# Start-up of the block: input loads, first RMS norm and transposes by token halves, and the first three weight products split across those halves

A Trainium2 kernel in Tile, reviewed for correctness before it was run.

## The reference

~~~python
import jax, jax.numpy as jnp
from jax import lax
import numpy as np
D_MODEL = 1024
BATCH = 1
SEQ = 512
DEPTH = 1
CHUNK = 64
SSM_INNER = 1024
SSM_HEAD_DIM = 64
SSM_HEADS = SSM_INNER // SSM_HEAD_DIM
SSM_GROUPS = 2
SSM_STATE = 128
SSM_CONV = 4
SSM_CONV_DIM = SSM_INNER + 2 * SSM_GROUPS * SSM_STATE
LRU_WIDTH = 1024
LRU_BLOCKS = 16
LRU_BLOCK = LRU_WIDTH // LRU_BLOCKS
LRU_CONV = 4
LRU_C = 8.0
FFN_DIM = 3072
FFN_CONV = 3
N_BRANCHES = 2
RMS_EPS = 1e-6
IN_SPLITS = (
    SSM_INNER,
    SSM_INNER + SSM_CONV_DIM,
    SSM_INNER + SSM_CONV_DIM + SSM_HEADS,
    SSM_INNER + SSM_CONV_DIM + SSM_HEADS + LRU_WIDTH,
    SSM_INNER + SSM_CONV_DIM + SSM_HEADS + 2 * LRU_WIDTH,
)
N_IN = SSM_INNER + SSM_CONV_DIM + SSM_HEADS + 2 * LRU_WIDTH + N_BRANCHES * D_MODEL
kernel_name = "hybrid_ssd_rglru_gated_merge_convffn"
def rmsnorm(x, w):
    xf = x.astype(jnp.float32)
    y = xf * lax.rsqrt(jnp.mean(xf * xf, axis=-1, keepdims=True) + RMS_EPS)
    return (y * w.astype(jnp.float32)).astype(x.dtype)
def causal_dwconv(x, w, b):
    k = w.shape[0]
    out = lax.conv_general_dilated(
        x, w[:, None, :].astype(x.dtype), window_strides=(1,), padding=[(k - 1, 0)],
        dimension_numbers=("NWC", "WIO", "NWC"), feature_group_count=x.shape[-1])
    return out + b
def ssd_chunked(xh, dt, a, bm, cm):
    b, s = xh.shape[:2]
    c = s // CHUNK
    e = SSM_HEADS // SSM_GROUPS
    x = xh.reshape(b, c, CHUNK, SSM_GROUPS, e, SSM_HEAD_DIM)
    dtc = dt.reshape(b, c, CHUNK, SSM_GROUPS, e)
    bc = bm.reshape(b, c, CHUNK, SSM_GROUPS, SSM_STATE)
    cc = cm.reshape(b, c, CHUNK, SSM_GROUPS, SSM_STATE)
    a_dt = (dtc * a.reshape(SSM_GROUPS, e)).transpose(0, 3, 4, 1, 2)
    a_cs = jnp.cumsum(a_dt, axis=-1)
    xdt = x * dtc[..., None]
    causal = jnp.tril(jnp.ones((CHUNK, CHUNK), dtype=bool))
    seg = a_cs[..., :, None] - a_cs[..., None, :]
    decay = jnp.exp(jnp.where(causal, seg, -jnp.inf))
    cb = jnp.einsum("bclgn,bcsgn->bgcls", cc, bc)
    y_diag = jnp.einsum("bgcls,bgecls,bcsgep->bclgep", cb, decay, xdt)
    decay_states = jnp.exp(a_cs[..., -1:] - a_cs)
    states = jnp.einsum("bclgn,bgecl,bclgep->cbgepn", bc, decay_states, xdt)
    chunk_decay = jnp.exp(a_cs[..., -1]).transpose(3, 0, 1, 2)
    def step(h, inp):
        st, dec = inp
        return h * dec[..., None, None] + st, h
    h0 = jnp.zeros(states.shape[1:], states.dtype)
    _, prev = lax.scan(step, h0, (states, chunk_decay))
    y_off = jnp.einsum("bclgn,cbgepn,bgecl->bclgep", cc, prev, jnp.exp(a_cs))
    return (y_diag + y_off).reshape(b, s, SSM_HEADS, SSM_HEAD_DIM)
def ssd_mixer(u_z, u_xbc, u_dt, conv_w, conv_b, dt_bias, a_log, d_skip, norm_w):
    b, s = u_z.shape[:2]
    xbc = jax.nn.silu(causal_dwconv(u_xbc, conv_w, conv_b)).astype(jnp.float32)
    xs, bm, cm = jnp.split(xbc, [SSM_INNER, SSM_INNER + SSM_GROUPS * SSM_STATE], axis=-1)
    dt = jax.nn.softplus(u_dt.astype(jnp.float32) + dt_bias.astype(jnp.float32))
    a = -jnp.exp(a_log.astype(jnp.float32))
    xh = xs.reshape(b, s, SSM_HEADS, SSM_HEAD_DIM)
    y = ssd_chunked(xh, dt, a,
                    bm.reshape(b, s, SSM_GROUPS, SSM_STATE),
                    cm.reshape(b, s, SSM_GROUPS, SSM_STATE))
    y = y + d_skip.astype(jnp.float32)[:, None] * xh
    yg = (y.reshape(b, s, SSM_INNER) * jax.nn.silu(u_z.astype(jnp.float32)))
    yg = yg.reshape(b, s, SSM_GROUPS, SSM_INNER // SSM_GROUPS)
    yg = yg * lax.rsqrt(jnp.mean(yg * yg, axis=-1, keepdims=True) + RMS_EPS)
    yg = yg.reshape(b, s, SSM_INNER) * norm_w.astype(jnp.float32)
    return yg.astype(u_z.dtype)
def rglru_mixer(u_y, u_x, conv_w, conv_b, wr, br, wi, bi, lam):
    b, s = u_x.shape[:2]
    gate = jax.nn.gelu(u_y, approximate=True)
    xc = causal_dwconv(u_x, conv_w, conv_b)
    xb = xc.reshape(b, s, LRU_BLOCKS, LRU_BLOCK)
    r = jax.nn.sigmoid(jnp.einsum("bshi,hij->bshj", xb, wr) + br).reshape(b, s, LRU_WIDTH)
    i = jax.nn.sigmoid(jnp.einsum("bshi,hij->bshj", xb, wi) + bi).reshape(b, s, LRU_WIDTH)
    log_a = -LRU_C * r.astype(jnp.float32) * jax.nn.softplus(-lam.astype(jnp.float32))
    a = jnp.exp(log_a)
    mult = jnp.sqrt(-jnp.expm1(2.0 * log_a))
    bx = mult * i.astype(jnp.float32) * xc.astype(jnp.float32)
    def combine(lhs, rhs):
        a1, b1 = lhs
        a2, b2 = rhs
        return a1 * a2, a2 * b1 + b2
    _, h = lax.associative_scan(combine, (a, bx), axis=1)
    return (h.astype(u_x.dtype) * gate)
def setup_inputs(seed: int = 0) -> dict:
    key = jax.random.key(seed)
    ks = jax.random.split(key, 32)
    L = DEPTH
    f32 = jnp.float32
    def nrm(k, shape, scale):
        return jax.random.normal(k, shape, f32) * scale
    def gain(k, shape):
        return 1.0 + 0.05 * jax.random.normal(k, shape, f32)
    dt0 = jnp.exp(jax.random.uniform(ks[8], (L, SSM_HEADS), f32, np.log(1e-3), np.log(1e-1)))
    a_c = jax.random.uniform(ks[16], (L, LRU_WIDTH), f32, 0.9, 0.999)
    a0 = a_c ** (1.0 / LRU_C)
    return {
        "x": nrm(ks[0], (BATCH, SEQ, D_MODEL), 1.0),
        "mix_pre_norm": gain(ks[1], (L, D_MODEL)),
        "mix_post_norm": gain(ks[2], (L, D_MODEL)),
        "w_in": nrm(ks[3], (L, D_MODEL, N_IN), D_MODEL ** -0.5),
        "ssm_conv_w": nrm(ks[4], (L, SSM_CONV, SSM_CONV_DIM), SSM_CONV ** -0.5),
        "ssm_conv_b": nrm(ks[5], (L, SSM_CONV_DIM), 0.02),
        "ssm_dt_bias": dt0 + jnp.log(-jnp.expm1(-dt0)),
        "ssm_a_log": jnp.log(jax.random.uniform(ks[6], (L, SSM_HEADS), f32, 1.0, 16.0)),
        "ssm_d": 1.0 + 0.1 * jax.random.normal(ks[7], (L, SSM_HEADS), f32),
        "ssm_norm": gain(ks[9], (L, SSM_INNER)),
        "w_proj_ssm": nrm(ks[10], (L, SSM_INNER, D_MODEL), SSM_INNER ** -0.5),
        "lru_conv_w": nrm(ks[11], (L, LRU_CONV, LRU_WIDTH), LRU_CONV ** -0.5),
        "lru_conv_b": nrm(ks[12], (L, LRU_WIDTH), 0.02),
        "lru_wr": nrm(ks[13], (L, LRU_BLOCKS, LRU_BLOCK, LRU_BLOCK), LRU_BLOCK ** -0.5),
        "lru_br": nrm(ks[14], (L, LRU_BLOCKS, LRU_BLOCK), 0.02),
        "lru_wi": nrm(ks[15], (L, LRU_BLOCKS, LRU_BLOCK, LRU_BLOCK), LRU_BLOCK ** -0.5),
        "lru_bi": nrm(ks[17], (L, LRU_BLOCKS, LRU_BLOCK), 0.02),
        "lru_lambda": jnp.log(a0) - jnp.log1p(-a0),
        "w_proj_lru": nrm(ks[18], (L, LRU_WIDTH, D_MODEL), LRU_WIDTH ** -0.5),
        "gate_b": nrm(ks[19], (L, N_BRANCHES, D_MODEL), 0.02),
        "w_out": nrm(ks[20], (L, D_MODEL, D_MODEL), D_MODEL ** -0.5),
        "ffn_pre_norm": gain(ks[21], (L, D_MODEL)),
        "ffn_post_norm": gain(ks[22], (L, D_MODEL)),
        "w_ffn_up": nrm(ks[23], (L, D_MODEL, 2 * FFN_DIM), D_MODEL ** -0.5),
        "ffn_conv_w": nrm(ks[24], (L, FFN_CONV, 2 * FFN_DIM), FFN_CONV ** -0.5),
        "ffn_conv_b": nrm(ks[25], (L, 2 * FFN_DIM), 0.02),
        "w_ffn_down": nrm(ks[26], (L, FFN_DIM, D_MODEL), FFN_DIM ** -0.5),
    }
def reference(x, mix_pre_norm, mix_post_norm, w_in, ssm_conv_w, ssm_conv_b, ssm_dt_bias,
              ssm_a_log, ssm_d, ssm_norm, w_proj_ssm, lru_conv_w, lru_conv_b, lru_wr, lru_br,
              lru_wi, lru_bi, lru_lambda, w_proj_lru, gate_b, w_out, ffn_pre_norm,
              ffn_post_norm, w_ffn_up, ffn_conv_w, ffn_conv_b, w_ffn_down):
    b, s, _ = x.shape
    for l in range(DEPTH):
        h = rmsnorm(x, mix_pre_norm[l])
        u = h @ w_in[l]
        u_z, u_xbc, u_dt, u_ly, u_lx, u_g = jnp.split(u, list(IN_SPLITS), axis=-1)
        y_a = ssd_mixer(u_z, u_xbc, u_dt, ssm_conv_w[l], ssm_conv_b[l], ssm_dt_bias[l],
                        ssm_a_log[l], ssm_d[l], ssm_norm[l])
        y_b = rglru_mixer(u_ly, u_lx, lru_conv_w[l], lru_conv_b[l], lru_wr[l], lru_br[l],
                          lru_wi[l], lru_bi[l], lru_lambda[l])
        g = jax.nn.sigmoid(u_g.reshape(b, s, N_BRANCHES, D_MODEL) + gate_b[l])
        merged = g[:, :, 0, :] * (y_a @ w_proj_ssm[l]) + g[:, :, 1, :] * (y_b @ w_proj_lru[l])
        x = x + rmsnorm(merged @ w_out[l], mix_post_norm[l])
        h = rmsnorm(x, ffn_pre_norm[l])
        up = causal_dwconv(h @ w_ffn_up[l], ffn_conv_w[l], ffn_conv_b[l])
        f_gate, f_val = jnp.split(up, 2, axis=-1)
        f = (jax.nn.gelu(f_gate, approximate=True) * f_val) @ w_ffn_down[l]
        x = x + rmsnorm(f, ffn_post_norm[l])
    return x
_drawn_inputs = setup_inputs
def setup_inputs(seed=0):
    import zlib
    import numpy as np
    out = dict(_drawn_inputs(seed))
    spreads = {}
    factors = {'lru_br': 40.59, 'lru_bi': 26.916, 'gate_b': 8.0, 'ffn_conv_b': 3.349}
    for name, (base, spread) in spreads.items():
        noise = np.random.default_rng([zlib.crc32(name.encode()), seed]).standard_normal(out[name].shape)
        drawn = base * np.exp(spread * noise) if base else spread * noise
        out[name] = __import__('jax').numpy.asarray(drawn.astype(out[name].dtype))
    for name, factor in factors.items():
        out[name] = (out[name] * factor).astype(out[name].dtype)
    return out
~~~

## The kernel before

This version passed the check below.

~~~python
from contextlib import ExitStack
import concourse.bass as bass
import concourse.tile as tile
from concourse import mybir
from concourse._compat import with_exitstack
from concourse.masks import make_identity
F32 = mybir.dt.float32
F32R = mybir.dt.float32r
I32 = mybir.dt.int32
AF = mybir.ActivationFunctionType
ALU = mybir.AluOpType
P = 128
D = 1024
S = 512
KT = D // P
TT = S // P
HEADS = 16
HD = 64
FF = 3072
NF = FF // P
EPS = 1e-6
DT_SLAB = 1
C_SCW, C_SCB = 0, 48
C_LCW, C_LCB = 60, 92
C_BR, C_BI, C_GB = 100, 108, 116
C_LAM = 132
C_FCW, C_FCB = 140, 284
C_PRE, C_SSM, C_PRE2 = 332, 340, 348
N_PC = 356
R_POST, R_POST2, R_HEAD = 0, D, 2 * D
N_ROW = 2 * D + 48
class InOrder:
    def __init__(self, tc, engine):
        self.tc, self.engine, self.on = tc, engine, True
    def __getattr__(self, name):
        op = getattr(self.engine, name)
        if not self.on:
            return op
        return lambda *args, **kw: self.tc.keep_in_program_order(op(*args, **kw))
@with_exitstack
def block_kernel(ctx: ExitStack, tc, x, slabs, wgate, pc, rows, out):
    nc = tc.nc
    V, A, PE = (InOrder(tc, e) for e in (nc.vector, nc.scalar, nc.tensor))
    G = nc.gpsimd
    const = ctx.enter_context(tc.tile_pool(name="const", bufs=1))
    big = ctx.enter_context(tc.tile_pool(name="big", bufs=2))
    wts = ctx.enter_context(tc.tile_pool(name="wts", bufs=3))
    work = ctx.enter_context(tc.tile_pool(name="work", bufs=2))
    tiny = ctx.enter_context(tc.tile_pool(name="tiny", bufs=4))
    psum = ctx.enter_context(tc.tile_pool(name="psum", bufs=8, space=bass.MemoryType.PSUM))
    dram = ctx.enter_context(tc.tile_pool(name="dram", bufs=1, space=bass.MemoryType.DRAM))
    def ps():
        return psum.tile([P, S], F32, tag="ps", name="ps")
    def tmp():
        return work.tile([P, S], F32, tag="tmp", name="tmp", bufs=7)
    def quad():
        return work.tile([P, D], F32, tag="quad", name="quad", bufs=5)
    def big16(tag, dt):
        return big.tile([P, 8, S], dt, tag=tag, name=tag, bufs=2)
    def lru8(dt):
        return big.tile([P, 4, S], dt, tag="L", name="L", bufs=4)
    def mm(acc, lhsT, rhs, start=True, stop=True):
        PE.matmul(acc, lhsT=lhsT, rhs=rhs, start=start, stop=stop)
    def mm3(acc, lhi, llo, rhi, rlo, start, stop):
        mm(acc, lhi, rhi, start, False)
        mm(acc, lhi, rlo, False, False)
        mm(acc, llo, rhi, False, stop)
    def transpose(dst, src):
        PE.transpose(dst, src, ident)
    xts = []
    for t in range(TT):
        xt = quad()
        nc.sync.dma_start(out=xt, in_=x[t * P:(t + 1) * P, :])
        xts.append(xt)
    ident = const.tile([P, P], F32, name="ident")
    make_identity(nc, ident)
    pcs = const.tile([P, N_PC], F32, name="pcs")
    nc.sync.dma_start(out=pcs, in_=pc)
    hrow = const.tile([P, 48], F32, name="hrow")
    nc.sync.dma_start(out=hrow, in_=rows[0:1, R_HEAD:R_HEAD + 48].partition_broadcast(P))
    pending, steps = [], []
    count = {"slab": 0}
    def after(n, fn):
        pending.append((count["slab"] + n, fn))
    def step(cost, fn, *args):
        steps.append((cost, fn, args))
    def next_slab():
        steps.append(None)
    def tick(budget=0.0):
        low_parts()
        count["slab"] += 1
        while True:
            due = [p for p in pending if p[0] <= count["slab"]]
            if not due:
                break
            pending.remove(due[0])
            due[0][1]()
        while steps and budget:
            if steps[0] is None:
                steps.pop(0)
                return
            if steps[0][0] > budget:
                return
            cost, fn, args = steps.pop(0)
            budget -= cost
            fn(*args)
    n_slabs = slabs.shape[0]
    stream = {"load": 0, "split": 0, "use": 0}
    raws, splits, places, late = {}, {}, {}, []
    AHEAD, EARLY, WARM = 2, 4, 24
    def load_slab():
        i = stream["load"]
        if i < n_slabs:
            raws[i] = wts.tile([P, D], F32, tag="raw", name="raw")
            nc.sync.dma_start(out=raws[i], in_=slabs[i])
            stream["load"] += 1
    def split_slab():
        i = stream["split"]
        if i >= n_slabs:
            return
        while stream["load"] <= i:
            load_slab()
        raw = raws.pop(i)
        if i == DT_SLAB:
            hi, lo = wts.tile([P, D], F32R, tag="whi", name="whi"), None
            A.copy(hi, raw)
            h3, r3 = (a.rearrange("p (k c) -> p k c", k=KT)[:, :, 16:32] for a in (hi, raw))
            V.tensor_sub(h3, r3, h3.bitcast(F32))
        else:
            if i in places:
                hi, lo = places[i]()
            else:
                hi = wts.tile([P, D], F32R, tag="whi", name="whi")
                lo = wts.tile([P, D], F32R, tag="wlo", name="wlo")
            A.copy(hi, raw)
            late.append((lo, raw, hi.bitcast(F32)))
        splits[i] = hi, lo
        stream["split"] += 1
        while stream["load"] < min(n_slabs, stream["split"] + 3):
            load_slab()
    def low_parts():
        while late:
            V.tensor_sub(*late.pop(0))
    def slab(ahead=AHEAD):
        i = stream["use"]
        stream["use"] += 1
        low_parts()
        prefetch(ahead)
        if stream["split"] < i + 2:
            low_parts()
        return splits.pop(i)
    def prefetch(n):
        while stream["split"] < min(n_slabs, stream["use"] + n):
            split_slab()
    def split(hi, lo, src):
        A.copy(hi, src)
        V.tensor_sub(lo, src, hi.bitcast(F32))
    def split_scaled(hi, lo, src, w):
        A.mul(hi, src, w)
        V.scalar_tensor_tensor(out=lo, in0=src, scalar=w, in1=hi.bitcast(F32),
                               op0=ALU.mult, op1=ALU.subtract)
    def accumulate(acc, w, acts, tk=slice(0, S)):
        for k in range(KT):
            c = slice(k * P, (k + 1) * P)
            hi, lo = (a[k] if isinstance(a, list) else a[:, k, :] for a in acts)
            mm3(acc[:, tk], w[0][:, c], w[1][:, c], hi[:, tk], lo[:, tk], k == 0, k == KT - 1)
    def product(acts):
        w = slab()
        acc = ps()
        accumulate(acc, w, acts)
        return acc
    def conv(acc, w0, bias, taps):
        t = tmp()
        A.activation(t, acc, AF.Identity, bias=pcs[:, bias:bias + 1],
                     scale=pcs[:, w0 + taps - 1:w0 + taps])
        for d in range(1, taps):
            w = w0 + taps - 1 - d
            V.scalar_tensor_tensor(out=t[:, d:], in0=acc[:, :S - d], scalar=pcs[:, w:w + 1],
                                   in1=t[:, d:], op0=ALU.mult, op1=ALU.add)
        low_parts()
        return t
    eps = const.tile([P, 3], F32, name="eps")
    for n, f in enumerate((1, 4, 16)):
        G.memset(eps[:, n:n + 1], f * EPS)
    EPS1, EPS4, EPS16 = (eps[:, n:n + 1] for n in range(3))
    def use_sqrt():
        A.activation(tiny.tile([P, 1], F32, tag="ready", name="ready"), EPS1, AF.Sqrt)
    def sumsq(src, s=None, junk=None):
        if s is None:
            s = tiny.tile([P, 1], F32, tag="ssq", name="ssq", bufs=16)
        if junk is None:
            junk = work.tile([P, S], F32, tag="junk", name="junk", bufs=1)
        A.activation(junk, src, AF.Square, accum_out=s)
        return s
    def inv_rms(parts, width, e):
        n = parts[0].shape[1]
        def t(name):
            return tiny.tile([P, n], F32, tag=f"{name}{n}", name=name, bufs=4 if n == 1 else 1)
        for s in parts[:-1]:
            b = t("mean")
            A.activation(b, s, AF.Identity, scale=1.0 / width, bias=e)
            e = b
        r = t("root")
        A.activation(r, parts[-1], AF.Sqrt, scale=1.0 / width, bias=e)
        v = t("var")
        V.tensor_scalar(out=v, in0=parts[-1], scalar1=1.0 / width, scalar2=e,
                        op0=ALU.mult, op1=ALU.add)
        V.reciprocal(r, r)
        q = t("step")
        if n == 1:
            V.scalar_tensor_tensor(out=q, in0=r, scalar=v, in1=r, op0=ALU.mult, op1=ALU.mult)
        else:
            V.tensor_mul(q, r, r)
            V.tensor_mul(q, q, v)
        V.tensor_scalar(out=q, in0=q, scalar1=-0.5, scalar2=1.5, op0=ALU.mult, op1=ALU.add)
        return r, q
    def scale(out, src, r):
        V.tensor_scalar(out=out, in0=src, scalar1=r[0], scalar2=r[1], op0=ALU.mult, op1=ALU.mult)
    use_sqrt()
    hT = big16("H", F32R), big16("H", F32R)
    junk = work.tile([P, D], F32, tag="M", name="squares", bufs=1)
    tps = [ps() for _ in range(KT)]
    for k in range(WARM):
        PE.transpose(tps[k % KT][:, 0:P], ident, ident)
    for t in range(TT):
        scale(xts[t], xts[t], inv_rms([sumsq(xts[t], junk=junk)], D, EPS1))
        for k in range(KT):
            transpose(tps[k][:, t * P:(t + 1) * P], xts[t][:, k * P:(k + 1) * P])
    prefetch(1)
    low_parts()
    for k in range(KT):
        split_scaled(hT[0][:, k, :], hT[1][:, k, :], tps[k], pcs[:, C_PRE + k:C_PRE + k + 1])
        if k == 3:
            prefetch(2)
            low_parts()
    V.on = False
    def causal(value, name):
        m = const.tile([P, P], F32, name=name)
        G.memset(m, value)
        G.affine_select(out=m, in_=m, compare_op=ALU.is_ge, fill=0.0, base=0,
                        pattern=[[1, P]], channel_multiplier=-1)
        return m
    tri = causal(1.0, "tri")
    quart = causal(0.25, "quart")
    ones = const.tile([P, P], F32, name="ones")
    G.memset(ones, 1.0)
    halfb = const.tile([P, 32], F32, name="halfb")
    V.tensor_scalar_mul(halfb, pcs[:, C_BR:C_BR + 32], 0.5)
    nsp4 = const.tile([P, 8], F32, name="nsp4")
    nega = const.tile([P, HEADS], F32, name="nega")
    def softplus(u, e):
        n = u.shape[1]
        den = tiny.tile([P, n], F32, tag="spd", name="spd", bufs=1)
        V.tensor_scalar_add(den, e, 2.0)
        V.reciprocal(den, den)
        s = tiny.tile([P, n], F32, tag="sps", name="sps", bufs=1)
        V.tensor_mul(s, e, den)
        s2 = tiny.tile([P, n], F32, tag="spq", name="spq", bufs=1)
        V.tensor_mul(s2, s, s)
        p = tiny.tile([P, n], F32, tag="spp", name="spp", bufs=1)
        V.tensor_scalar_mul(p, s2, 1.0 / 17.0)
        for m in range(15, 1, -2):
            V.scalar_tensor_tensor(out=p, in0=p, scalar=1.0 / m, in1=s2, op0=ALU.add, op1=ALU.mult)
        V.scalar_tensor_tensor(out=p, in0=p, scalar=1.0, in1=s, op0=ALU.add, op1=ALU.mult)
        V.tensor_scalar_mul(p, p, 2.0)
        V.scalar_tensor_tensor(out=p, in0=u, scalar=0.0, in1=p, op0=ALU.max, op1=ALU.add)
        return p
    def ssd_input(j, dst=None):
        acc = product(hT)
        t = conv(acc, C_SCW + 4 * j, C_SCB + j, 4)
        s = tmp()
        A.activation(s, t, AF.Tanh, scale=0.5)
        V.scalar_tensor_tensor(out=s if dst is None else dst, in0=s, scalar=1.0, in1=t,
                               op0=ALU.add, op1=ALU.mult)
        return s
    def to_tokens(src, dst):
        tp = ps()
        for c in range(TT):
            transpose(tp[:, c * P:(c + 1) * P], src[:, c * P:(c + 1) * P])
        A.copy(dst, tp.rearrange("p (c n) -> p c n", c=TT))
    NH = TT * HEADS
    dtv = {}
    def dt_product():
        w = slab()[0]
        acc = ps()
        for k in range(KT):
            c = slice(k * P, (k + 1) * P)
            mm(acc, w[:, c], hT[0][:, k, :], k == 0, False)
            mm(acc, w[:, c], hT[1][:, k, :], False, k == KT - 1)
        raw = tmp()
        V.tensor_copy(raw[:32, :], acc[:32, :])
        after(2, lambda: dt_tokens(raw))
    def dt_tokens(raw):
        tp = ps()
        for c in range(TT):
            PE.transpose(tp[:, c * 32:(c + 1) * 32], raw[:32, c * P:(c + 1) * P], ident[:32, :32])
        tp = tp[:, :TT * 32].rearrange("p (c w h) -> p c w h", c=TT, w=2)
        udt = tiny.tile([P, NH + 8], F32, tag="udt", name="udt", bufs=1)
        u3 = udt[:, :NH].rearrange("p (c h) -> p c h", c=TT)
        V.tensor_add(u3, tp[:, :, 0, :], hrow[:, 0:16].unsqueeze(1).broadcast_to([P, TT, HEADS]))
        V.tensor_add(u3, u3, tp[:, :, 1, :])
        V.tensor_scalar_mul(udt[:, NH:], pcs[:, C_LAM:C_LAM + 8], -1.0)
        e = tiny.tile([P, NH + 8], F32, tag="spe", name="spe", bufs=1)
        V.scalar_tensor_tensor(out=e, in0=udt, scalar=-1.0, in1=udt, op0=ALU.mult, op1=ALU.min)
        after(1, lambda: dt_exp(udt, e))
    def dt_exp(udt, e):
        A.activation(e, e, AF.Exp)
        A.activation(nega, hrow[:, 16:32], AF.Exp)
        after(1, lambda: dt_steps(udt, e))
    def dt_steps(udt, e):
        V.tensor_scalar_mul(nega, nega, -1.0)
        dt = softplus(udt, e)
        V.tensor_scalar_mul(nsp4, dt[:, NH:], -4.0)
        dt = dt[:, :NH]
        adt = tiny.tile([P, NH], F32, tag="adt", name="adt", bufs=1)
        V.tensor_mul(adt.rearrange("p (c h) -> p c h", c=TT),
                     dt.rearrange("p (c h) -> p c h", c=TT),
                     nega.unsqueeze(1).broadcast_to([P, TT, HEADS]))
        dtv["dt"], dtv["adt"] = dt, adt
        after(2, dt_sums)
    def dt_sums():
        adt = dtv["adt"]
        cps = ps()
        mm(cps[:, 0:NH], tri, adt)
        mm(cps[:, NH:2 * NH], ones, adt)
        cps2 = ps()
        mm(cps2[:NH, 0:P], adt, tri)
        acsT = tiny.tile([NH, P], F32, tag="acsT", name="acsT", bufs=1)
        V.tensor_copy(acsT, cps2[:NH, 0:P])
        acsD = dram.tile([NH, P], F32, name="acsD")
        nc.sync.dma_start(out=acsD, in_=acsT)
        sums = tiny.tile([P, 3 * NH], F32, tag="acs", name="acs", bufs=1)
        V.tensor_copy(sums[:, 0:2 * NH], cps[:, 0:2 * NH])
        acs, tot, rest = (sums[:, i * NH:(i + 1) * NH] for i in range(3))
        V.tensor_sub(rest, tot, acs)
        dtv.update(acs=acs, sums=sums, acsD=acsD)
        after(1, dt_factors)
    def dt_factors():
        e = tiny.tile([P, 3 * NH], F32, tag="esum", name="esum", bufs=1)
        A.activation(e, dtv["sums"], AF.Exp)
        eacs, cdec, wdd = (e[:, i * NH:(i + 1) * NH] for i in range(3))
        V.scalar_tensor_tensor(out=wdd, in0=wdd, scalar=0.25, in1=dtv["dt"],
                               op0=ALU.mult, op1=ALU.mult)
        dtv.update(eacs=eacs, cdec=cdec, wdd=wdd)
    Bc = quad().rearrange("p (g t) -> p g t", g=2)
    ssd_input(8, Bc[:, 0, :])
    tick()
    dt_product()
    tick()
    Bt = quad().rearrange("p (c g n) -> p c g n", c=TT, g=2)
    after(3, lambda: to_tokens(Bc[:, 0, :], Bt[:, :, 0, :]))
    ssd_input(9, Bc[:, 1, :])
    tick()
    after(3, lambda: to_tokens(Bc[:, 1, :], Bt[:, :, 1, :]))
    Cc = quad().rearrange("p (g t) -> p g t", g=2)
    for g in range(2):
        ssd_input(10 + g, Cc[:, g, :])
        tick()
    xs = big.tile([P, TT, D], F32, tag="C", name="xs", bufs=2)
    zs = big.tile([P, TT, D], F32, tag="C", name="zs", bufs=2)
    prev = quad().rearrange("p (g f) -> p g f", g=2)
    dskip = hrow[:, 32:48]
    ssq = tiny.tile([P, 2 * TT], F32, tag="ysq", name="ysq", bufs=1)
    ssd = {}
    def per_head(ap, h0, n, width):
        return ap[:, h0:h0 + n].unsqueeze(2).broadcast_to([P, n, width])
    def heads(ap, n):
        return ap.rearrange("p (h d) -> p h d", h=n)
    def half(c, g):
        return xs[:, c, g * S:(g + 1) * S]
    def decay_load(c):
        tk = slice(c * P, (c + 1) * P)
        m = work.tile([P, HEADS, P], F32, tag="M", name="M", bufs=1)
        nc.sync.dma_start(
            out=m.rearrange("p h t -> p (h t)"),
            in_=dtv["acsD"][c * HEADS:(c + 1) * HEADS, :].rearrange("h t -> (h t)").unsqueeze(0)
            .partition_broadcast(P))
        cb = ps()
        for g in range(2):
            mm(cb[:, g * P:(g + 1) * P], Bc[:, g, tk], Cc[:, g, tk])
        cbm = tiny.tile([P, 2, P], F32, tag="cbm", name="cbm", bufs=2)
        V.tensor_mul(cbm, cb[:, 0:2 * P].rearrange("p (g t) -> p g t", g=2),
                     quart.unsqueeze(1).broadcast_to([P, 2, P]))
        ssd["m"], ssd["cbm"] = m, cbm
    def decay_exp(c, g):
        m = ssd["m"]
        for h in range(8 * g, 8 * g + 8):
            A.activation(m[:, h, :], m[:, h, :], AF.Relu, scale=-1.0,
                         bias=dtv["acs"][:, c * HEADS + h:c * HEADS + h + 1])
        mg = m[:, 8 * g:8 * g + 8, :]
        A.activation(mg, mg, AF.Exp, scale=-1.0)
    def decay_mask(g):
        mg = ssd["m"][:, 8 * g:8 * g + 8, :]
        V.tensor_mul(mg, mg, ssd["cbm"][:, g, :].unsqueeze(1).broadcast_to([P, 8, P]))
    def scale_inputs(c):
        h0 = c * HEADS
        xv = heads(xs[:, c, :], HEADS)
        if c < TT - 1:
            ssd["xw"] = [tmp(), tmp()]
            for g in range(2):
                V.tensor_mul(heads(ssd["xw"][g], 8), xv[:, 8 * g:8 * g + 8, :],
                             per_head(dtv["wdd"], h0 + 8 * g, 8, HD))
        ssd["xdt"] = quad()
        V.tensor_mul(heads(ssd["xdt"], HEADS), xv, per_head(dtv["dt"], h0, HEADS, HD))
    def skip(c):
        xv = heads(xs[:, c, :], HEADS)
        V.tensor_mul(xv, xv, per_head(dskip, 0, HEADS, HD))
    def carry(c, g):
        h0 = c * HEADS + 8 * g
        if c > 0:
            yo = ps()
            mm(yo, Cc[:, g, c * P:(c + 1) * P], prev[:, g, :])
        if c < TT - 1:
            st = ps()
            mm(st, Bt[:, c, g, :], ssd["xw"][g])
        if c > 0:
            y2 = tmp()
            V.tensor_mul(heads(y2, 8), heads(yo, 8), per_head(dtv["eacs"], h0, 8, HD))
            V.tensor_add(half(c, g), half(c, g), y2)
        if 0 < c < TT - 1:
            pv = heads(prev[:, g, :], 8)
            V.tensor_mul(pv, pv, per_head(dtv["cdec"], h0, 8, HD))
            V.tensor_add(prev[:, g, :], prev[:, g, :], st)
        elif c == 0:
            V.tensor_copy(prev[:, g, :], st)
    def intra(c, g):
        yd = ps()
        for e in range(8):
            h = 8 * g + e
            mm(yd[:, e * HD:(e + 1) * HD], ssd["m"][:, h, :], ssd["xdt"][:, h * HD:(h + 1) * HD])
        V.tensor_add(half(c, g), half(c, g), yd)
    def gate(c, g):
        V.tensor_mul(half(c, g), half(c, g), zs[:, c, g * S:(g + 1) * S])
        sumsq(half(c, g), ssq[:, c * 2 + g:c * 2 + g + 1])
    yT, rms = [], []
    def ssd_norm():
        rms.extend(inv_rms([ssq], S, EPS16))
        lo = [lru8(F32R), lru8(F32R)]
        yT.extend([big16("C", F32R), [lo[k // 4][:, k % 4, :] for k in range(KT)]])
    def ssd_scale(c, g):
        i = c * 2 + g
        scale(half(c, g), half(c, g), [f[:, i:i + 1] for f in rms])
    def ssd_channels(k):
        tp = ps()
        for c in range(TT):
            transpose(tp[:, c * P:(c + 1) * P], xs[:, c, k * P:(k + 1) * P])
        split_scaled(yT[0][:, k, :], yT[1][k], tp, pcs[:, C_SSM + k:C_SSM + k + 1])
    def ssd_chunk(c):
        step(1.2 if c == TT - 1 else 2.4, scale_inputs, c)
        step(1.2, skip, c)
        next_slab()
        for g in range(2):
            step(0.2, decay_exp, c, g)
            step(2.4 if c else 0.6, carry, c, g)
            next_slab()
            step(1.2, decay_mask, g)
        step(0.7, intra, c, 0)
        next_slab()
        step(0.7, intra, c, 1)
        if c < TT - 1:
            step(0.3, decay_load, c + 1)
    for c in range(2):
        ssd_chunk(c)
    for j in range(KT):
        s = ssd_input(j)
        after(2, lambda s=s, j=j: to_tokens(s, xs[:, :, j * P:(j + 1) * P]))
        if j == 4:
            after(2, lambda: decay_load(0))
        tick()
    for j in range(2):
        accs = [ps() for _ in range(TT)]
        for kp in range(4):
            whi, wlo = slab()
            for c in range(TT):
                tk = slice(c * P, (c + 1) * P)
                for k2 in range(2):
                    k = 2 * kp + k2
                    w = slice(k2 * S, (k2 + 1) * S)
                    mm3(accs[c], hT[0][:, k, tk], hT[1][:, k, tk], whi[:, w], wlo[:, w],
                        k == 0, k == KT - 1)
                if kp == 3:
                    s = tmp()
                    A.activation(s, accs[c], AF.Tanh, scale=0.5)
                    V.scalar_tensor_tensor(out=zs[:, c, j * S:(j + 1) * S], in0=s, scalar=1.0,
                                           in1=accs[c], op0=ALU.add, op1=ALU.mult)
            tick(0.0 if kp == j == 0 else 3.9)
    for c in range(2):
        for g in range(2):
            step(0.7, gate, c, g)
    for c in range(2, TT):
        ssd_chunk(c)
        for g in range(2):
            step(0.7, gate, c, g)
    next_slab()
    step(1.0, ssd_norm)
    next_slab()
    for g in range(2):
        for c in range(TT):
            step(0.4, ssd_scale, c, g)
        next_slab()
        next_slab()
        for k in range(4 * g, 4 * g + 4):
            step(0.7, ssd_channels, k)
        next_slab()
    hs = []
    grp = {}
    xcs = big16("Y", F32R).rearrange("p (i two) s -> p i two s", two=2)
    wgs = big16("Y", F32R).rearrange("p i (two w c) -> p i two w c", two=2, w=2)
    def lru_split(i, xc, wg):
        for hi, lo, src in ((wgs[:, i, 0], wgs[:, i, 1], wg), (xcs[:, i % 4, 0], xcs[:, i % 4, 1], xc)):
            V.tensor_copy(hi, src)
            V.tensor_sub(lo, src, hi.bitcast(F32))
    def lru_gates(i, xc):
        e = i % 4
        if e == 0:
            grp["t"] = lru8(F32), lru8(F32), lru8(F32)
        aa, uu, qq = grp["t"]
        gates = []
        for w in range(2):
            rp = ps()
            mm3(rp, wgs[:, i, 0, w], wgs[:, i, 1, w], xcs[:, i % 4, 0], xcs[:, i % 4, 1], True, True)
            s = tmp()
            A.activation(s, rp, AF.Tanh, bias=halfb[:, 8 * w + i:8 * w + i + 1], scale=0.5)
            gates.append(s)
        sp = nsp4[:, i:i + 1]
        A.activation(aa[:, e, :], gates[0], AF.Exp, bias=sp, scale=sp)
        A.activation(qq[:, e, :], gates[0], AF.Tanh, bias=sp, scale=sp)
        V.scalar_tensor_tensor(out=uu[:, e, :], in0=gates[1], scalar=1.0, in1=xc,
                               op0=ALU.add, op1=ALU.mult)
        A.activation(gates[0], aa[:, e, :], AF.Square)
        V.scalar_tensor_tensor(out=qq[:, e, :], in0=gates[0], scalar=1.0, in1=qq[:, e, :],
                               op0=ALU.add, op1=ALU.mult)
        if e == 3:
            A.activation(qq, qq, AF.Sqrt, scale=-0.25)
            V.tensor_mul(uu, uu, qq)
            hs.append(qq)
            pending.insert(0, (count["slab"] + 1, lambda: lru_scan(aa, uu, qq)))
    def lru_scan(aa, uu, qq):
        for e in range(4):
            V.tensor_tensor_scan(out=qq[:, e, :], data0=aa[:, e, :], data1=uu[:, e, :],
                                 initial=0.0, op0=ALU.mult, op1=ALU.add)
    for i in range(KT):
        wg = tiny.tile([P, 2, P], F32, tag="wg", name="wg", bufs=2)
        tc.keep_in_program_order(nc.sync.dma_start(out=wg, in_=wgate[i]))
        acc = product(hT)
        xc = conv(acc, C_LCW + 4 * i, C_LCB + i, 4)
        after(2, lambda i=i, xc=xc, wg=wg: lru_split(i, xc, wg))
        after(3, lambda i=i, xc=xc: lru_gates(i, xc))
        tick((3.9, 3.9, 0, 0, 0, 0, 0, 0)[i])
    ybT = []
    def lru_out(i, acc):
        if not ybT:
            ybT.extend([big16("Y", F32R), big16("Y", F32R)])
        gl = tmp()
        A.activation(gl, acc, AF.Gelu_apprx_tanh)
        V.tensor_mul(gl, gl, hs[i // 4][:, i % 4, :])
        split(ybT[0][:, i, :], ybT[1][:, i, :], gl)
    for i in range(KT):
        acc = product(hT)
        after(2, lambda i=i, acc=acc: lru_out(i, acc))
        tick(0.0 if i < 3 else 2.6)
    m1 = []
    for j in range(KT):
        acc = product(hT)
        gb = tmp()
        A.activation(gb, acc, AF.Tanh, bias=halfb[:, 24 + j:25 + j], scale=0.5)
        tick(4.1)
        if j % 4 == 0:
            m1.append(lru8(F32))
        acc = product(ybT)
        V.scalar_tensor_tensor(out=m1[j // 4][:, j % 4, :], in0=gb, scalar=1.0, in1=acc,
                               op0=ALU.add, op1=ALU.mult)
        tick(4.1)
    assert not steps
    mT = big16("Y", F32R), big16("Y", F32R)
    for j in range(KT):
        acc = product(hT)
        ga = tmp()
        A.activation(ga, acc, AF.Tanh, bias=halfb[:, 16 + j:17 + j], scale=0.5)
        tick()
        acc = product(yT)
        V.scalar_tensor_tensor(out=ga, in0=ga, scalar=1.0, in1=acc, op0=ALU.add, op1=ALU.mult)
        V.tensor_add(ga, ga, m1[j // 4][:, j % 4, :])
        split(mT[0][:, j, :], mT[1][:, j, :], ga)
        tick()
    def row_tile(r0):
        r = quad()
        nc.sync.dma_start(out=r, in_=rows[0:1, r0:r0 + D].partition_broadcast(P))
        return r
    def norm_add(acts, n_slab, e, row, res, tail, lead, target, done):
        first = work.tile([P, TT, S], F32, tag="M", name="first", bufs=1)
        sums = []
        n_k = 2 * n_slab
        def accumulate_rows(acc, w, kp, c):
            for k2 in range(2):
                k = 2 * kp + k2
                ws = slice(k2 * S, (k2 + 1) * S)
                ahi, alo = acts(k)
                tk = slice(c * P, (c + 1) * P)
                mm3(acc, ahi[:, tk], alo[:, tk], w[0][:, ws], w[1][:, ws], k == 0, k == n_k - 1)
        for j in range(2):
            accs = [ps() for _ in range(TT)]
            n_end = tail if j else 1
            for kp in range(n_slab - n_end):
                w = slab(AHEAD if j else AHEAD + lead * kp)
                for c in range(TT):
                    accumulate_rows(accs[c], w, kp, c)
                tick()
            ws = [slab() for _ in range(n_end)]
            if j:
                prefetch(EARLY)
            for c in range(TT):
                for i in range(n_end):
                    accumulate_rows(accs[c], ws[i], n_slab - n_end + i, c)
                    if j and lead and c == TT - 1 and i == 0:
                        h2_pair(0)
                s = sumsq(accs[c])
                o = tmp() if j else first[:, c, :]
                V.tensor_mul(o, accs[c], row[:, j * S:(j + 1) * S])
                if j == 0:
                    sums.append(s)
                    continue
                r = inv_rms([sums[c], s], D, e)
                V.tensor_mul(r[0], r[0], r[1])
                for h, u in enumerate((first[:, c, :], o)):
                    src = res[c][:, h * S:(h + 1) * S]
                    dst = target(c, h)
                    V.scalar_tensor_tensor(out=dst, in0=u, scalar=r[0], in1=src,
                                           op0=ALU.mult, op1=ALU.add)
                    done(c, h, dst)
            for _ in range(n_end):
                tick()
    def macts(k):
        return mT[0][:, k, :], mT[1][:, k, :]
    row_post = row_tile(R_POST)
    x1s = []
    for t in range(TT):
        x1 = quad()
        nc.sync.dma_start(out=x1, in_=x[t * P:(t + 1) * P, :])
        x1s.append(x1)
    w2 = []
    def place_out(e):
        def get():
            if not w2:
                w2.extend([big16("H", F32R).rearrange("p (e h) s -> p e (h s)", h=2)
                           for _ in range(2)])
            return w2[0][:, e, :], w2[1][:, e, :]
        return get
    for e in range(4):
        places[stream["use"] + 4 + e] = place_out(e)
    up0 = stream["use"] + 8
    w4 = {}
    def place_up(e):
        def get():
            if e % 2 == 0:
                w4[e // 2] = [lru8(F32R).rearrange("p (e h) s -> p e (h s)", h=2)
                              for _ in range(2)]
            return tuple(w[:, e % 2, :] for w in w4[e // 2])
        return get
    for e in range(EARLY):
        places[up0 + e] = place_up(e)
    normed = []
    def pre2(c, h, x1):
        if h == 0:
            sums.clear()
        sums.append(sumsq(x1))
        if h == 1:
            f = inv_rms(sums, D, EPS1)
            xn = [tmp(), tmp()]
            for i in range(2):
                scale(xn[i], x1s[c][:, i * S:(i + 1) * S], f)
            normed.append(xn)
    sums = []
    use_sqrt()
    h2T = big16("C", F32R), big16("C", F32R)
    def h2_pair(q):
        tk = slice(2 * q * P, (2 * q + 2) * P)
        for kp in range(KT // 2):
            tp = ps()
            for k2 in range(2):
                k = 2 * kp + k2
                for e in range(2):
                    c = 2 * q + e
                    o = (2 * k2 + e) * P
                    transpose(tp[:, o:o + P], normed[c][k // 4][:, k % 4 * P:(k % 4 + 1) * P])
            for k2 in range(2):
                k = 2 * kp + k2
                split_scaled(h2T[0][:, k, tk], h2T[1][:, k, tk], tp[:, k2 * 2 * P:(k2 + 1) * 2 * P],
                             pcs[:, C_PRE2 + k:C_PRE2 + k + 1])
    A.on = False
    norm_add(macts, 4, EPS4, row_post, x1s, 4, 1,
             lambda c, h: x1s[c][:, h * S:(h + 1) * S], pre2)
    early = []
    for _ in range(EARLY):
        w, acc = slab(0), ps()
        accumulate(acc, w, h2T, slice(0, 2 * P))
        early.append((acc, w))
        if len(early) == EARLY - 1:
            h2_pair(1)
    prefetch(AHEAD)
    def up_product():
        if not early:
            acc = product(h2T)
        else:
            acc, w = early.pop(0)
            accumulate(acc, w, h2T, slice(2 * P, S))
        tick()
        return acc
    A.on = True
    f16 = {}
    def facts(k):
        if k < 8:
            kind, key, w = "H", 0, 8
        elif k < 16:
            kind, key, w = "L", 1 + (k - 8) // 4, 4
        else:
            kind, key, w = "Y", 3, 8
        if key not in f16:
            f16[key] = tuple(big16(kind, F32R) if w == 8 else lru8(F32R) for _ in range(2))
        hi, lo = f16[key]
        return hi[:, k % w, :], lo[:, k % w, :]
    for i in range(NF):
        gt = conv(up_product(), C_FCW + 3 * i, C_FCB + i, 3)
        vt = conv(up_product(), C_FCW + 3 * (NF + i), C_FCB + NF + i, 3)
        A.activation(gt, gt, AF.Gelu_apprx_tanh)
        V.tensor_mul(gt, gt, vt)
        split(*facts(i), gt)
    row_post2 = row_tile(R_POST2)
    def store(c, h, o):
        nc.sync.dma_start(out=out[c * P:(c + 1) * P, h * S:(h + 1) * S], in_=o)
    use_sqrt()
    norm_add(facts, 12, EPS1, row_post2, x1s, 3, 0, lambda c, h: tmp(), store)
_PARAMS = ["x", "slabs", "wgate", "pc", "rows"]
def _layout(x, mix_pre_norm, mix_post_norm, w_in, ssm_conv_w, ssm_conv_b, ssm_dt_bias, ssm_a_log,
            ssm_d, ssm_norm, w_proj_ssm, lru_conv_w, lru_conv_b, lru_wr, lru_br, lru_wi, lru_bi,
            lru_lambda, w_proj_lru, gate_b, w_out, ffn_pre_norm, ffn_post_norm, w_ffn_up,
            ffn_conv_w, ffn_conv_b, w_ffn_down):
    import numpy as np
    def cols(w):
        n = w.shape[1] // P
        return w.reshape(KT, P, n, P).transpose(2, 1, 0, 3).reshape(n, P, D)
    def rws(w):
        n = w.shape[0] // (2 * P)
        return w.reshape(n, 2, P, 2, S).transpose(3, 0, 2, 1, 4).reshape(2 * n, P, D)
    def pair(a, b):
        return np.stack([a, b], 1).reshape(-1, P, D)
    w = np.asarray(w_in)[0]
    o = np.cumsum([0, D, D, 512, HEADS, D, D, D, D])
    z, xi, bc, dtw, ly, lx, ga, gb = (w[:, o[i]:o[i + 1]] for i in range(8))
    up = cols(np.asarray(w_ffn_up)[0])
    dts = np.zeros((1, P, KT, 8, HEADS), np.float32)
    dts[0, :, :, :2] = dtw.reshape(KT, P, 1, HEADS).transpose(1, 0, 2, 3)
    dts = dts.reshape(1, P, D)
    slabs = np.concatenate([
        cols(bc)[:1], dts, cols(bc)[1:], cols(xi), rws(z), cols(lx), cols(ly),
        pair(cols(gb), cols(np.asarray(w_proj_lru)[0])),
        pair(cols(ga), cols(np.asarray(w_proj_ssm)[0])),
        rws(np.asarray(w_out)[0]),
        pair(up[:NF], up[NF:]),
        rws(np.asarray(w_ffn_down)[0]),
    ])
    wgate = np.zeros((8, P, 2, P), np.float32)
    for n, g in enumerate((lru_wr, lru_wi)):
        g = np.asarray(g)[0].reshape(8, 2, HD, HD)
        for e in range(2):
            s = slice(e * HD, (e + 1) * HD)
            wgate[:, s, n, s] = g[:, e]
    def chan(v, n):
        v = np.asarray(v)[0].reshape(-1, n, P)
        return v.transpose(2, 1, 0).reshape(P, -1)
    pc = np.concatenate([
        chan(ssm_conv_w, 12), chan(ssm_conv_b, 12), chan(lru_conv_w, 8), chan(lru_conv_b, 8),
        chan(lru_br, 8), chan(lru_bi, 8), chan(np.asarray(gate_b).reshape(1, 1, 2 * D), 16),
        chan(lru_lambda, 8), chan(ffn_conv_w, 48), chan(ffn_conv_b, 48),
        chan(mix_pre_norm, 8), chan(ssm_norm, 8), chan(ffn_pre_norm, 8)], 1)
    rows = np.concatenate([np.asarray(v)[0].reshape(-1) for v in (
        mix_post_norm, ffn_post_norm, ssm_dt_bias, ssm_a_log, ssm_d)]).reshape(1, N_ROW)
    return dict(x=np.asarray(x)[0], slabs=slabs, wgate=wgate, pc=pc, rows=rows)
def kernel(**inputs):
    import numpy as np
    import concourse.bacc as bacc
    from concourse.bass_utils import run_bass_kernel_spmd
    arrays = {k: np.ascontiguousarray(v) for k, v in _layout(**inputs).items()}
    nc = bacc.Bacc("TRN2", target_bir_lowering=False, num_devices=1,
                   dynamic_dma_scratch_size=2048)
    args = [nc.dram_tensor(n, arrays[n].shape, mybir.dt.from_np(arrays[n].dtype),
                           kind="ExternalInput").ap() for n in _PARAMS]
    args.append(nc.dram_tensor("out", (S, D), F32, kind="ExternalOutput").ap())
    with tile.TileContext(nc) as tc:
        block_kernel(tc, *args)
    r = run_bass_kernel_spmd(nc, [arrays], core_ids=[0])
    return r.results[0]["out"].reshape(1, S, D)
~~~

## The change

The change shortens the start of the kernel. Only two x tiles are loaded before the first weight slab, the per-channel constants move to the scalar DMA queue, and the first norm and its transposes are handled in two halves of 256 tokens. The first three products (slab 0, the dt slab, slab 2) begin on the first half while the second half is still being normalised, and `product` and `dt_product` later finish them from the `begun` list. The reciprocal-root part of `inv_rms` becomes `inv_root`, so that the ScalarE and VectorE parts of the norm can be issued separately.

~~~diff
--- before.py
+++ after.py
@@ -67,18 +67,19 @@
         mm(acc, llo, rhi, False, stop)
     def transpose(dst, src):
         PE.transpose(dst, src, ident)
     xts = []
-    for t in range(TT):
-        xt = quad()
-        nc.sync.dma_start(out=xt, in_=x[t * P:(t + 1) * P, :])
-        xts.append(xt)
+    def load_x(n):
+        for t in range(len(xts), n):
+            xt = quad()
+            nc.sync.dma_start(out=xt, in_=x[t * P:(t + 1) * P, :])
+            xts.append(xt)
+    load_x(2)
+    pcs = const.tile([P, N_PC], F32, name="pcs")
+    nc.scalar.dma_start(out=pcs, in_=pc)
     ident = const.tile([P, P], F32, name="ident")
     make_identity(nc, ident)
-    pcs = const.tile([P, N_PC], F32, name="pcs")
-    nc.sync.dma_start(out=pcs, in_=pc)
     hrow = const.tile([P, 48], F32, name="hrow")
-    nc.sync.dma_start(out=hrow, in_=rows[0:1, R_HEAD:R_HEAD + 48].partition_broadcast(P))
     pending, steps = [], []
     count = {"slab": 0}
     def after(n, fn):
         pending.append((count["slab"] + n, fn))
@@ -106,9 +107,9 @@
             fn(*args)
     n_slabs = slabs.shape[0]
     stream = {"load": 0, "split": 0, "use": 0}
     raws, splits, places, late = {}, {}, {}, []
-    AHEAD, EARLY, WARM = 2, 4, 24
+    AHEAD, EARLY, WARM = 2, 4, 20
     def load_slab():
         i = stream["load"]
         if i < n_slabs:
             raws[i] = wts.tile([P, D], F32, tag="raw", name="raw")
@@ -164,8 +165,13 @@
             c = slice(k * P, (k + 1) * P)
             hi, lo = (a[k] if isinstance(a, list) else a[:, k, :] for a in acts)
             mm3(acc[:, tk], w[0][:, c], w[1][:, c], hi[:, tk], lo[:, tk], k == 0, k == KT - 1)
     def product(acts):
+        if begun:
+            acc, w = begun.pop(0)
+            accumulate(acc, w, acts, TK[1])
+            prefetch(min(AHEAD, 3 - len(begun)))
+            return acc
         w = slab()
         acc = ps()
         accumulate(acc, w, acts)
         return acc
@@ -201,10 +207,15 @@
             A.activation(b, s, AF.Identity, scale=1.0 / width, bias=e)
             e = b
         r = t("root")
         A.activation(r, parts[-1], AF.Sqrt, scale=1.0 / width, bias=e)
+        return inv_root(parts[-1], r, width, e)
+    def inv_root(s, r, width, e):
+        n = s.shape[1]
+        def t(name):
+            return tiny.tile([P, n], F32, tag=f"{name}{n}", name=name, bufs=4 if n == 1 else 1)
         v = t("var")
-        V.tensor_scalar(out=v, in0=parts[-1], scalar1=1.0 / width, scalar2=e,
+        V.tensor_scalar(out=v, in0=s, scalar1=1.0 / width, scalar2=e,
                         op0=ALU.mult, op1=ALU.add)
         V.reciprocal(r, r)
         q = t("step")
         if n == 1:
@@ -215,25 +226,79 @@
         V.tensor_scalar(out=q, in0=q, scalar1=-0.5, scalar2=1.5, op0=ALU.mult, op1=ALU.add)
         return r, q
     def scale(out, src, r):
         V.tensor_scalar(out=out, in0=src, scalar1=r[0], scalar2=r[1], op0=ALU.mult, op1=ALU.mult)
+    load_slab()
+    load_x(TT)
+    load_slab()
+    load_slab()
+    nc.sync.dma_start(out=hrow, in_=rows[0:1, R_HEAD:R_HEAD + 48].partition_broadcast(P))
     use_sqrt()
     hT = big16("H", F32R), big16("H", F32R)
     junk = work.tile([P, D], F32, tag="M", name="squares", bufs=1)
-    tps = [ps() for _ in range(KT)]
+    tps = [[ps() for _ in range(KT // 2)] for _ in range(2)]
     for k in range(WARM):
-        PE.transpose(tps[k % KT][:, 0:P], ident, ident)
-    for t in range(TT):
-        scale(xts[t], xts[t], inv_rms([sumsq(xts[t], junk=junk)], D, EPS1))
+        PE.transpose(tps[0][k % 4][:, 0:P], ident, ident)
+    root = {}
+    def norm_root(t):
+        q = sumsq(xts[t], junk=junk)
+        r = tiny.tile([P, 1], F32, tag="root1", name="root")
+        A.activation(r, q, AF.Sqrt, scale=1.0 / D, bias=EPS1)
+        root[t] = q, r
+    def norm_scale(t):
+        scale(xts[t], xts[t], inv_root(*root[t], D, EPS1))
+    def norm_turn(t):
         for k in range(KT):
-            transpose(tps[k][:, t * P:(t + 1) * P], xts[t][:, k * P:(k + 1) * P])
-    prefetch(1)
+            o = (2 * (k % 2) + t % 2) * P
+            transpose(tps[t // 2][k // 2][:, o:o + P], xts[t][:, k * P:(k + 1) * P])
+    TK = slice(0, 2 * P), slice(2 * P, S)
+    def h_hi(q, k):
+        A.mul(hT[0][:, k, TK[q]], tps[q][k // 2][:, TK[k % 2]], pcs[:, C_PRE + k:C_PRE + k + 1])
+    def h_lo(q, k):
+        V.scalar_tensor_tensor(out=hT[1][:, k, TK[q]], in0=tps[q][k // 2][:, TK[k % 2]],
+                               scalar=pcs[:, C_PRE + k:C_PRE + k + 1],
+                               in1=hT[0][:, k, TK[q]].bitcast(F32), op0=ALU.mult, op1=ALU.subtract)
+    def dt_half(w, acc, q):
+        for k in range(KT):
+            c = slice(k * P, (k + 1) * P)
+            mm(acc[:, TK[q]], w[0][:, c], hT[0][:, k, TK[q]], k == 0, False)
+            mm(acc[:, TK[q]], w[0][:, c], hT[1][:, k, TK[q]], False, k == KT - 1)
+    def first_weights():
+        i = stream["use"]
+        stream["use"] += 1
+        return splits.pop(i)
+    for t in range(2):
+        norm_root(t)
+    for t in range(2):
+        norm_scale(t)
+        norm_turn(t)
+    split_slab()
     low_parts()
     for k in range(KT):
-        split_scaled(hT[0][:, k, :], hT[1][:, k, :], tps[k], pcs[:, C_PRE + k:C_PRE + k + 1])
-        if k == 3:
-            prefetch(2)
-            low_parts()
+        h_hi(0, k)
+        if k in (1, 4):
+            norm_root(2 + k // 4)
+    for k in range(KT):
+        h_lo(0, k)
+        if k in (2, 6):
+            norm_scale(2 + k // 6)
+    w = first_weights()
+    begun = [(ps(), w)]
+    accumulate(*begun[0], hT, TK[0])
+    norm_turn(2)
+    split_slab()
+    w = first_weights()
+    begun.append((ps(), w))
+    dt_half(w, begun[1][0], 0)
+    norm_turn(3)
+    split_slab()
+    low_parts()
+    w = first_weights()
+    begun.append((ps(), w))
+    accumulate(*begun[2], hT, TK[0])
+    for k in range(KT):
+        h_hi(1, k)
+        h_lo(1, k)
     V.on = False
     def causal(value, name):
         m = const.tile([P, P], F32, name=name)
         G.memset(m, value)
@@ -280,14 +345,11 @@
         A.copy(dst, tp.rearrange("p (c n) -> p c n", c=TT))
     NH = TT * HEADS
     dtv = {}
     def dt_product():
-        w = slab()[0]
-        acc = ps()
-        for k in range(KT):
-            c = slice(k * P, (k + 1) * P)
-            mm(acc, w[:, c], hT[0][:, k, :], k == 0, False)
-            mm(acc, w[:, c], hT[1][:, k, :], False, k == KT - 1)
+        acc, w = begun.pop(0)
+        dt_half(w, acc, 1)
+        prefetch(min(AHEAD, 3 - len(begun)))
         raw = tmp()
         V.tensor_copy(raw[:32, :], acc[:32, :])
         after(2, lambda: dt_tokens(raw))
     def dt_tokens(raw):
~~~

## The check

The check is the build for the chip, then a run in the instruction-level simulator with its race detector on. The run must end, and the outputs must be finite and agree with the reference within bounds. The ways it can end:

A. it passes
B. a data race: two accesses to the same memory (SBUF, PSUM or DRAM) that nothing orders, a PSUM bank conflict among them
C. a semaphore race: a wait that different increments can meet, or an increment or clear that is not ordered with a wait and can change what the wait sees
D. deadlock or hang: instructions wait on each other for ever, whether the build finds the cycle, the simulator stops, or the run times out
E. NaN or inf turns up in an output or on the way
F. wrong values: finite, but they differ from the reference by more than the check allows
G. a read of memory that was never written or still holds another tile's data, or an access out of bounds
H. the build refuses the kernel: no space, an operand or instruction that the hardware rules do not allow, or a check of the builder such as low-precision accumulation
I. the chip stops the program with an error

## The review, before the run

**PSUM slots (tag `ps`, 8 banks).** The order of first writes is `tps[0]` (4), `begun[0]`, `tps[1]` (4), `begun[1]`, `begun[2]`.
- `begun[0]` takes the fifth bank and `tps[1][0..2]` take the last three. `tps[1][3]` needs a bank back from `tps[0]`.
- All readers of `tps[0]` are the `h_hi(0,k)` and `h_lo(0,k)` calls, which come earlier. `accumulate(*begun[0], hT, TK[0])` needs them all anyway.
- At the peak, `begun` holds 3 banks and `tps[1]` holds 4, which is 7 of 8. There is no cycle.

**Transpose layout.** `o = (2 * (k % 2) + t % 2) * P` puts even k in columns 0:256 and odd k in 256:512, with token tiles in order inside each half. `h_hi` and `h_lo` read `tps[q][k // 2][:, TK[k % 2]]` and write `hT[..][:, k, TK[q]]`. This matches.

**Two k values in one bank.** ScalarE may want `h_hi(0,1)` while VectorE wants `h_lo(0,0)` on the same bank. Tile orders same-bank pairs within a tensor. The unchanged `h2_pair` and the `sumsq(accs[c])` / `V.tensor_mul(o, accs[c], …)` pair already have this pattern and passed.

**Accumulation in halves.** The second half's `k == 0` start clears the written-bits of the whole bank, but not the data (Trainium skill, "PSUM — Partial Sum Buffer"). The first half's group is already closed with `k == KT - 1`. The `early` list in the FFN does the same and passed. Nothing reads the accumulator until both halves are done.

**Weight slots (`whi`, `wlo`, `raw`, 3 each).**
- hi0, hi1 and hi2 are live across the start. hi3 is split only in the first `product`, after the `TK[1]` accumulation that frees hi0: `min(AHEAD, 3 - len(begun))` = min(2, 3-2) = 1, so split reaches 4 with use = 3.
- In `dt_product` the value is 2. hi4 takes hi1's slot, after `dt_half(w, acc, 1)`.
- In the third product split is already 5. The next `slab()` (i = 3) splits slab 5 into hi2's slot. This is the old steady state, so the later `places[stream["use"] + …]` keys still match.
- lo0, lo2 and lo3 fill `wlo`; lo4 reuses lo0's slot after its last reader.
- Raw loads 3, 4 and 5 wait for raws 0, 1 and 2, whose copies and low parts come before the work that depends on those loads.

**Low parts.** The `begun` branch skips the `low_parts()` calls in `slab()`. The `late` list is empty on entry. lo3 is made in `conv`'s `low_parts()` and lo4 in the following `tick()`, both before use.

**In-order engines.**
- ScalarE: roots 0 and 1, hi0, `h_hi(0,·)` with roots 2 and 3 between, hi1, hi2, `h_hi(1,·)`.
- VectorE: scales 0 and 1, lo0, `h_lo(0,·)` with scales 2 and 3, the dt subtraction, lo2, `h_lo(1,·)`.
- PE: turns 0 and 1, product 0, turn 2, dt, turn 3, product 2.
- Every dependency points backwards in program order.

**Indices.** `2 + k // 4` for k = 1, 4 gives tiles 2, 3. `2 + k // 6` for k = 2, 6 gives tiles 2, 3.

**`begun` order.** Slab 0, `DT_SLAB`, slab 2 matches the order `ssd_input(8)`, `dt_product`, `ssd_input(9)`. The dt weight is `(hi, None)`, and only `w[0]` is used.

**Uninitialised reads.** The first-half products read only `TK[0]` of `hT`, all of which is written. The warm-up transposes are overwritten before any read.

**Small tiles.** `root1` has 4 slots in both places. Four roots are made at the start, and `ssq` has 16.

**DMA.** `pcs` on the scalar queue is a plain fp32 load, which that queue may issue. `hrow` is loaded well before `dt_tokens`. The x tiles take 4 of the 5 `quad` slots in the same order as before.

**Python scope.** `begun` and `TK` are bound before the first `product` call, and no closure depends on the outer `w`.

**Numerics.** Each column sees the same products in the same order. `inv_root(q, r, D, EPS1)` repeats the old formula.

The place that deserves the least trust is the hand-over from `begun` to `slab()`, where the prefetch depth must not ask for a weight slot that is still waiting for its second half. The counts above close it.

A 0.87, B 0.03, C 0.01, D 0.04, E 0.005, F 0.02, G 0.01, H 0.01, I 0.005

Forecast: A.

## The result

The version passed the check. It also gave the right result on a Trainium2 chip.

## Why

**ScalarE order against weight slots.** `whi` has three slots, and hi0, hi1 and hi2 fill them at the start. A fourth split has to take hi0's slot. hi0's last reader is the second-half `accumulate(acc, w, acts, TK[1])` in `product`, which needs the `h_hi(1, k)` results from ScalarE. The code therefore takes the first three weights with `first_weights()`, which never prefetches, and calls `split_slab()` exactly three times before the `h_hi(1, k)` loop. hi3 is first written inside `product`, after that accumulate.

A plain `slab()` for the third weight would have run `prefetch(2)` with use = 3 and split slabs 3 and 4 there. In code order, the hi3 copy (the waiter) would stand first, the `h_hi(1, k)` calls next and hi0's last reader on PE after those. ScalarE keeps program order, so the copy would wait for a matmul that needs work behind the copy: a cycle. This is traced from the code, not run.

**The later prefetch limit.** `prefetch(min(AHEAD, 3 - len(begun)))` gives 1 in the first product and 2 in `dt_product`. hi3 takes hi0's slot and hi4 takes hi1's, each after its last read. In the third product nothing is split, because split is already 5. Using the full `AHEAD` of 2 in the first product looks like a stall rather than a cycle: by then the `h_hi(1, k)` and `h_lo(1, k)` calls are behind, so PE can finish the second halves without the blocked copy. Not run.

**PSUM banks.** First writes are `tps[0]` (4 banks), `begun[0]` (1), `tps[1]` (4), `begun[1]` and `begun[2]`. The eighth bank is reached at `tps[1][2]`, so `tps[1][3]` needs a bank back from `tps[0]`. All readers of `tps[0]` are the `h_hi(0, k)` and `h_lo(0, k)` calls, which precede `norm_turn(2)` and do not depend on it.

With the old eight tiles, each holding all 512 tokens, `begun[0]` would have needed a ninth bank. No bank could have been freed until tokens 256 to 511 were transposed, and those transposes stand after `begun[0]`'s matmuls on the in-order PE. Grouping `tps` by halves removes that cycle. The old layout with the new order was not run.

**Accumulation in two halves.** The second half opens with `k == 0` into a bank whose columns 0:256 already hold sums. The start flag clears written-bits over the bank but leaves the data alone. The first half was closed at `k == KT - 1` and receives no further matmul, so its sums stay. Interleaving the two halves per k would have let the second start turn the first half's next add into an overwrite. The FFN's `early` list already used the two-half form in the passing version.

**Index match.** `norm_turn` writes column block `2 * (k % 2) + t % 2` of `tps[t // 2][k // 2]`, and `h_hi` and `h_lo` read `TK[k % 2]` of the same tile. Using `TK[q]` on the read side would have taken the other channel block for half of the k values: finite, wrong numbers.

**Low parts.** The `begun` branch skips `slab()`'s `low_parts()`. lo0 and lo2 are flushed explicitly, lo3 in `conv`, and lo4 at the head of the next `tick()`, all before use.

**What is not settled.** The pass and the right chip result show that the whole holds. No run isolates one of these guards, and no timing is shown, so the evidence does not say whether the start became faster.

## On a chip

The check counts a PSUM bank conflict among its races, and Tile orders same-bank pairs within a tensor. ScalarE and VectorE reading at the same time one PSUM bank, such as one that now holds two k blocks, raises an error and spoils reads on silicon by the Trainium skill, "PSUM — Partial Sum Buffer". The reported chip result was right, so that is answered for what was run; speed on the chip rests on nothing shown.

## The review in hindsight

The forecast was right. The deciding step was the pair of engine-order lists and slot counts, summed up as "Every dependency points backwards in program order", together with the bank count, where `tps[1][3]` waits for readers of `tps[0]` that "come earlier". The "7 of 8" holds once `tps[0]` is released. These steps close the two cycles traced above.

One real weakness is the choice of the least trusted place. The review named the hand-over where prefetch "must not ask for a weight slot that is still waiting for its second half", without saying what would follow. At that point the `h_hi(1, k)` and `h_lo(1, k)` calls are already behind, so prefetching the full `AHEAD` of 2 there would, as traced from the code, delay ScalarE rather than form a cycle.

The sharper edge is earlier: three `split_slab()` calls and `first_weights()` before `h_hi(1, k)`. A fourth split there would put a ScalarE copy ahead of the work that frees its slot. The review's ScalarE list contains the needed order, but it does not say why the helper avoids `slab()`.

## What to carry to other kernels

When a product is begun on half its input and finished later, its weight tile and accumulator bank stay live across the gap, so recount the slots of both pools at that point. For each new tile that needs a freed slot, find every access of the old one, reads and writes, and check that neither these accesses nor anything they depend on stands behind the new tile's first write on an in-order engine. When one PSUM bank is filled in two column groups, issue the first group's last matmul before the second start flag, because that flag clears the written-bits of the whole bank, in the partition quadrants its matmul writes, but not the data.
